# A change to a kernel

A Trainium2 kernel in raw Bass. Each change is traced through the code before it is run; then its result is given, and at the end why.

## The inputs

From the reference program:

~~~python
D_MODEL = 1024
BATCH = 1
SEQ = 128
DEPTH = 2
DEC_BATCH = 1
DEC_SEQ = 512
PAST_LEN = 128
GRID_W = 64
RET_HEADS = 4
RET_DK = 128
RET_DV = 256
RET_QK_W = RET_HEADS * RET_DK
RET_V_W = RET_HEADS * RET_DV
RET_CHUNK = 128
NA_HEADS = 8
NA_DH = 64
NA_W = NA_HEADS * NA_DH
NA_WIN_H = 8
NA_WIN_W = 16
Q_BLOCK = 128
D_FF = -(-8 * D_MODEL // (3 * 256)) * 256
ROPE_BASE = 10000.0
EPS = 1e-6
IN_WIDTHS = (RET_QK_W, RET_QK_W, RET_V_W, RET_V_W, NA_W, NA_W, NA_W)
IN_WIDTH = sum(IN_WIDTHS)
kernel_name = 'hybrid_retention_natten_diffusion_step'
_drawn_inputs = setup_inputs
def setup_inputs(seed: int = 0) -> dict:
    key = jax.random.key(seed)
    ks = jax.random.split(key, 24)
    f32 = jnp.float32
    nrm = lambda k, shape, s: jax.random.normal(k, shape, f32) * s
    gamma0 = 1.0 - 2.0 ** (-5.0 - np.arange(RET_HEADS, dtype=np.float32))
    logit0 = jnp.asarray(np.log(gamma0 / (1.0 - gamma0)), f32)
    return {
        'x_prompt': nrm(ks[0], (BATCH, SEQ, D_MODEL), 1.0),
        'x_sample': nrm(ks[1], (DEC_BATCH, DEC_SEQ, D_MODEL), 1.0),
        'cache_na_k': nrm(ks[2], (DEC_BATCH, DEPTH, PAST_LEN, NA_HEADS, NA_DH), 1.0),
        'cache_na_v': nrm(ks[3], (DEC_BATCH, DEPTH, PAST_LEN, NA_HEADS, NA_DH), 1.0),
        'state_ret': nrm(ks[4], (DEC_BATCH, DEPTH, 2, RET_HEADS, RET_DK, RET_DV), 0.5),
        'c': nrm(ks[5], (DEC_BATCH, D_MODEL), 1.0),
        'c_ctx': nrm(ks[6], (D_MODEL,), 1.0),
        'w_ada': nrm(ks[7], (DEPTH, D_MODEL, 6 * D_MODEL), 0.5 * D_MODEL ** -0.5),
        'b_ada': nrm(ks[8], (DEPTH, 6 * D_MODEL), 0.01),
        'norm_pre_mix': 1.0 + nrm(ks[9], (DEPTH, D_MODEL), 0.05),
        'norm_post_mix': 1.0 + nrm(ks[10], (DEPTH, D_MODEL), 0.05),
        'norm_pre_ffn': 1.0 + nrm(ks[11], (DEPTH, D_MODEL), 0.05),
        'norm_post_ffn': 1.0 + nrm(ks[12], (DEPTH, D_MODEL), 0.05),
        'w_in': nrm(ks[13], (DEPTH, D_MODEL, IN_WIDTH), D_MODEL ** -0.5),
        'ret_decay_logit': logit0[None, None, :] + nrm(ks[14], (DEPTH, 2, RET_HEADS), 0.1),
        'ret_gn_gain': 1.0 + nrm(ks[15], (DEPTH, RET_V_W), 0.05),
        'na_rpb': nrm(ks[16], (DEPTH, NA_HEADS, 2 * NA_WIN_H - 1, 2 * NA_WIN_W - 1), 0.02),
        'w_ret_out': nrm(ks[17], (DEPTH, RET_V_W, D_MODEL), RET_V_W ** -0.5),
        'w_na_out': nrm(ks[18], (DEPTH, NA_W, D_MODEL), NA_W ** -0.5),
        'w_gate': nrm(ks[19], (DEPTH, D_MODEL, 2 * D_MODEL), D_MODEL ** -0.5),
        'w_o': nrm(ks[20], (DEPTH, D_MODEL, D_MODEL), D_MODEL ** -0.5),
        'w_ffn_gate': nrm(ks[21], (DEPTH, D_MODEL, D_FF), D_MODEL ** -0.5),
        'w_ffn_up': nrm(ks[22], (DEPTH, D_MODEL, D_FF), D_MODEL ** -0.5),
        'w_ffn_down': nrm(ks[23], (DEPTH, D_FF, D_MODEL), D_FF ** -0.5),
    }
def setup_inputs(seed=0):
    import zlib
    import numpy as np
    out = dict(_drawn_inputs(seed))
    spreads = {}
    factors = {'norm_post_ffn': 2.787, 'na_rpb': 45.981}
    for name, (base, spread) in spreads.items():
        noise = np.random.default_rng([zlib.crc32(name.encode()), seed]).standard_normal(out[name].shape)
        drawn = base * np.exp(spread * noise) if base else spread * noise
        out[name] = __import__('jax').numpy.asarray(drawn.astype(out[name].dtype))
    for name, factor in factors.items():
        out[name] = (out[name] * factor).astype(out[name].dtype)
    return out
~~~

## The kernel

This version passes the check below. Parts that the changes do not touch are left out, as marked.

~~~python
from contextlib import ExitStack, contextmanager
import numpy as np
import concourse.bass as bass
from concourse import mybir
P = 128
D = 1024
KD = D // P
NS, NP_ = 512, 128
T = NS + NP_
HALF = T // 2
DEPTH = 2
RH, DV = 4, 256
NPAIR = 4
GW, GR = 64, 8
WIN = 16
# ... lines 16 to 22 stand in the diff
OPEN = 1
K_SCALE = P ** -0.5
# ... lines 25 to 31 left out
N_PRE_MIX, N_POST_MIX, N_PRE_FFN, N_POST_FFN, GN, B_ADA = (KD * i for i in range(6))
SH1, SC1, G1, SH2, SC2, G2 = (KD * i for i in range(6))
BLOCKS = [(0, 2, 0), (0, 3, 1), (1, 3, 1), (2, 2, 2)]
# ... lines 35 to 41 left out
class Tally:
    def __init__(self, step=1):
        self.step, self.count, self.loops = step, 0, []
    def add(self, n=1):
        self.count += n * self.step
    def value(self, more=0):
        v = self.count + more * self.step
        for i, per in self.loops:
            v = i * per + v
        return v
# ... lines 52 to 55 left out
    def uses(self, back=0):
        v = (self.count - back) // 2
        for i, per in self.loops:
            assert per % 2 == 0
            v = i * (per // 2) + v
        return v
# ... lines 62 to 79 left out
class Slabs(Tally):
    def slot(self):
        return self.count % 2
    def uses(self):
        v = self.count // 2
        for i, per in self.loops:
            assert per % 2 == 0
            v = i * (per // 2) + v
        return v
@contextmanager
def loop(eng, trips, tallies):
    before = {t: t.count for t in tallies}
    with eng.Fori(0, trips) as i:
        for t, per in tallies.items():
            t.loops.append((i, per * t.step))
        yield i
    for t, per in tallies.items():
        assert t.count - before[t] == per * t.step, (per, (t.count - before[t]) / t.step)
        t.loops.pop()
        t.count = before[t] + trips * per * t.step
def build(nc, x_in, w_main, w_down, w_ada, params, decay, state_in, ctx_k, ctx_v, strips, cvec,
# ... lines 101 to 103 left out
    with ctx:
# ... lines 105 to 110 left out
        def fixed(name, shape, dt=F32):
            n = int(np.prod(shape[1:])) * (2 if dt in (F16,) else 4)
            t = at(name, shape, top[0], dt)
            top[0] += -(-n // 32) * 32
            return t
        def sem(name):
            return ctx.enter_context(nc.semaphore(name))
        hmh = fixed("hmh", [P, KD, T], F32R)
        hml = fixed("hml", [P, KD, T], F32R)
        raw = [fixed(f"raw{s}", [P, SLAB]) for s in range(2)]
        wh = [fixed(f"wh{s}", [P, SLAB], F32R) for s in range(2)]
        wl = [fixed(f"wl{s}", [P, SLAB], F32R) for s in range(2)]
        rope = fixed("rope", [P, 2, NS])
        rel = fixed("rel", [P, RELW], F16)
        pos = fixed("pos", [P, 2, NS], F16)
        mask = fixed("mask", [P, 896], F16)
# ... lines 127 to 134 stand in the diff
        lgh = fixed("lgh", [P, 3])
        gainh = fixed("gainh", [P, 2])
        zh = fixed("zh", [P, 2])
        cv = fixed("cv", [P, KD, 2])
        cs = fixed("cs", [P, KD, 2])
        mod = fixed("mod", [P, 6 * KD, 2])
        am1 = fixed("am1", [P, KD, 2])
        am2 = fixed("am2", [P, KD, 2])
        gm1 = fixed("gm1", [P, KD, 2])
        gm2 = fixed("gm2", [P, KD, 2])
# ... lines 145 to 148 left out
        Z = top[0]
        class Map:
            def __init__(self, start):
                self.p = Z + start
            def __call__(self, name, shape, dt=F32):
                n = int(np.prod(shape[1:])) * (2 if dt in (F16,) else 4)
                t = at(name, shape, self.p, dt)
                self.p += -(-n // 32) * 32
                assert self.p <= room, (name, self.p, room)
                return t
        B = KD * T * 4
# ... lines 160 to 179 left out
        pst = r1("pst", [P, 2, NS])
        r1.p = pst_at
# ... lines 182 to 189 stand in the diff
        n0 = Map(B)
        yna = n0("yna", [P, NPAIR, T])
        nva = n0.p
        nvh = n0("nvh", [P, 5, NS], F32R); nvl = n0("nvl", [P, 5, NS], F32R)
# ... lines 194 to 204 stand in the diff
        gate4 = m1("gate4", [P, 4, T]); mtmp = m1("mtmp", [P, T])
        m2 = Map(0); m2.p = m1.p
# ... lines 207 to 216 stand in the diff
        scratch_b.append(Map(2 * B)("ff_b", [P, 2, T]))
        unit = [ctx.enter_context(nc.psum_tensor(f"unit{i}", [P, 2, 512], F32)) for i in range(2)]
        sc = [ctx.enter_context(nc.psum_tensor(f"sc{i}", [P, 512], F32)) for i in range(2)]
        tp = [ctx.enter_context(nc.psum_tensor(f"tp{i}", [P, 512], F32)) for i in range(2)]
# ... lines 221 to 227 stand in the diff
        unit_hi, const_in, const_set, ada_used, cs_ready, mod_ready = sems("unit_hi const_in const_set ada_used cs_ready mod_ready")
        d_in, d_hi, d_lo = sems("d_in d_hi d_lo")
        sq_ready, sq_used, rstd_ready, xt_ready, f_ready, hm_ready = sems("sq_ready sq_used rstd_ready xt_ready f_ready hm_ready")
        osq_ready, ssq_added, accg_ready, xn_ready, x_saved, x_back = sems("osq_ready ssq_added accg_ready xn_ready x_saved x_back")
        lg_e, lg_z, lgh_ready, dexp_ready, swap_ready, roped, qk_hi, qk_ready = sems("lg_e lg_z lgh_ready dexp_ready swap_ready roped qk_hi qk_ready")
        qd_full, qd_hi, qd_ready, s0_in, s0_hi, s0_ready = sems("qd_full qd_hi qd_ready s0_in s0_hi s0_ready")
        sc_ready, p_full, p_hi, p_ready, kt_ready, kz_hi, kz_ready = sems("sc_ready p_full p_hi p_ready kt_ready kz_hi kz_ready")
        st_psum, st_ready, st_saved, ysq_ready, yret_ready = sems("st_psum st_ready st_saved ysq_ready yret_ready")
        yr_hi, yr_ready, merged_ready, yn_hi, yn_ready, m_hi, m_ready = sems("yr_hi yr_ready merged_ready yn_hi yn_ready m_hi m_ready")
        ck_in, ck_hi, ck_ready, cv_in, cv_hi, cv_ready, strip_in, strip_used = sems("ck_in ck_hi ck_ready cv_in cv_hi cv_ready strip_in strip_used")
        nsc_ready, s_ready, e_ready, t_ready, pt_hi, pt_ready, pt_used = sems("nsc_ready s_ready e_ready t_ready pt_hi pt_ready pt_used")
        nkst_ready, nvst_ready, nk_saved, nv_saved, y_saved = sems("nkst_ready nvst_ready nk_saved nv_saved y_saved")
# ... lines 240 to 243 left out
        def wait_constants(engine):
            engine.wait_ge(const_in, 16 * 6)
            for s_ in (st_saved, nk_saved, nv_saved):
                engine.wait_ge(s_, 16)
        def carry(engine):
            engine.sem_inc(carried, 1)
# ... lines 250 to 253 left out
        def row(ap):
            if len(ap.shape) == 3:
                return ap.rearrange("a p n -> (a p) n")
            return ap.rearrange("a p b n -> (a p) b n")
# ... lines 258 to 274 stand in the diff
            for to, of in ((par_all[:, :, :], params), (ident[:, :], ident_in), (rope[:, :, :], rope_in),
                           (rel[:, :], rel_in), (pos[:, :, :], pos_in), (mask[:, :], mask_in)):
                g.dma_start(to, of).then_inc(const_in, 16)
# ... lines 278 to 295 stand in the diff
                with loop(g, RH, {heads: 1}) as h:
                    g.wait_ge(s0_ready, heads.value() + OPEN)
                    carry(g)
                    g.dma_start(s0r[:, :, :], row(state_in[bass.ds(l * RH + h, 1), :, :, :])).then_inc(s0_in, 16)
                    g.wait_ge(st_ready, heads.value(1))
                    carry(g)
# ... lines 302 to 309 stand in the diff
                    g.dma_start(ckr[:, :], row(ctx_k[bass.ds(l * NPAIR + p, 1), :, :])).then_inc(ck_in, 16)
                    g.wait_ge(strip_used, pairs.value() + OPEN)
                    carry(g)
                    g.dma_start(strip[:, :, :], row(strips[bass.ds(l * NPAIR + p, 1), :, :, :])).then_inc(strip_in, 16)
                    g.wait_ge(nkst_ready, pairs.value(1))
# ... lines 315 to 323 stand in the diff
                g.dma_start(x[:, :, :], x_keep).then_inc(x_back, 16)
                g.wait_ge(ssq_added, lay.value() * 2 * KD + KD + OPEN)
                carry(g)
                with loop(g, FB, {downs: 1}) as i:
                    g.wait_ge(d_lo, downs.value() + OPEN)
                    carry(g)
                    g.dma_start(draw[:, :, :],
                                w_down[bass.ds(l * FB + i, 1), :, :].rearrange("a p (k n) -> (a p) k n", k=2)).then_inc(d_in, 16)
                    downs.add()
                lay.add()
            g.wait_ge(xn_ready, 2 * DEPTH * KD)
            g.dma_start(x_out, x[:, :, :]).then_inc(y_saved, 16)
            g.wait_ge(st_saved, 16 * DEPTH * RH + 16)
            g.wait_ge(nk_saved, 16 * DEPTH * NPAIR + 16)
            g.wait_ge(nv_saved, 16 * DEPTH + 16)
            g.wait_ge(y_saved, 16)
        @block.tensor
# ... lines 341 to 347 stand in the diff
                return pe.matmul(out, a[1], b[0], start=False, stop=last)
            def linear(w, acts, chunks, wait_chunk=None):
                u = U.take()
                for k in range(chunks):
                    if wait_chunk:
                        wait_chunk(k)
                    a, n, f, z = w(k), HALF, k == 0, k == chunks - 1
                    xs = [[t[:, k, h * n:(h + 1) * n] for t in acts] for h in range(2)]
                    for h in range(2):
                        pe.matmul(u[:, h, 0:n], a[0], xs[h][0], start=f, stop=False)
                        pe.matmul(u[:, h, 0:n], a[0], xs[h][1], start=False, stop=False)
                    for h in range(2):
                        mm = pe.matmul(u[:, h, 0:n], a[1], xs[h][0], start=False, stop=z)
                U.give(mm)
# ... lines 362 to 377 left out
            def stats(sq):
                u = U.take()
                for c in range(KD):
                    pe.wait_ge(sq_ready, sqs.value(c + 1))
                    for h in range(2):
                        mm = pe.matmul(u[:, h, 0:HALF], ones[:, :], sq[:, c % 2, h * HALF:(h + 1) * HALF],
                                       start=c == 0, stop=c == KD - 1)
                    if c < KD - 2:
                        mm.then_inc(sq_used, 1)
                U.give(mm)
                sqs.add(KD)
            def total(ssq, which):
                pe.wait_ge(ssq_added, which + OPEN)
                u = U.take()
                for h in range(2):
                    mm = pe.matmul(u[:, h, 0:HALF], ones[:, :], ssq[:, h * HALF:(h + 1) * HALF], start=True, stop=True)
# ... lines 394 to 413 stand in the diff
                    for hh in range(2):
                        w, _, _ = slab(256, KD)
                        linear(w(0), (hmh, hml), KD, hm_wait(0) if hh == 0 else None)
# ... lines 417 to 419 left out
                        pe.transpose(tp[0][:, 0:P], ks[:, NS:T], ident[:, :]).then_inc(kt_ready, 1)
# ... lines 421 to 459 left out
                        for h in range(2):
                            for c in range(2):
                                mm = pe.matmul(u[:, h, 0:HALF], ones[:, :], y[:, c, h * HALF:(h + 1) * HALF],
# ... lines 463 to 466 left out
                        for h in range(2):
                            for c in range(2):
                                mm = pe.matmul(u[:, h, 0:HALF], ones[:, :], sq2[:, c, h * HALF:(h + 1) * HALF],
# ... lines 470 to 482 stand in the diff
                carry(pe)
                with loop(pe, NPAIR // 2, {U: 8, S: 2, pairs: 2}) as pp:
                    for ph_ in range(2):
                        w, _, _ = slab(256, KD)
# ... lines 487 to 490 left out
                        pe.wait_ge(ck_ready, pairs.value(1) + OPEN)
# ... lines 492 to 531 left out
                        for v in range(12):
# ... lines 533 to 538 left out
                            if v >= 2:
                                mm = weigh(v - 2, ou)
# ... lines 541 to 543 left out
                        for t in range(5):
                            mm = pe.transpose(u[:, t // 4, t % 4 * P:(t % 4 + 1) * P], o[:, t, :], ident[:, :])
# ... lines 546 to 559 stand in the diff
                        linear(w(0), (mh, ml), KD, (lambda k: pe.wait_ge(m_ready, lay.value() * KD + k + 1)) if n == 0 else None)
                        linear(w(1), (mh, ml), KD)
                total(scratch_a[0], lay.value() * 2 * KD + KD)
                stats(scratch_a[2])
                def gate_up(first=False):
                    for n in range(2):
                        w, _, _ = slab(256, KD)
                        linear(w(0), (hmh, hml), KD, hm_wait(1) if first and n == 0 else None)
                        linear(w(1), (hmh, hml), KD)
# ... lines 569 to 576 left out
                with loop(pe, (FB - 1) // 2, {U: 24, S: 4, downs: 2}):
                    gate_up()
                    down(0)
                    gate_up()
                    down(1)
# ... lines 582 to 588 stand in the diff
            U = Units(act, unit, unit_ready, unit_free)
            S = Slabs()
            lay, heads, pairs, sqs, hms, downs, hids, osq = (Tally() for _ in range(8))
            def split():
                U.wait_all_done()
                n = S.slot()
                act.wait_ge(raw_in[n], (S.uses() + 1) * 16)
                act.activation(wh[n][:, :], raw[n][:, :], ACT.Copy).then_inc(w_hi[n], 1)
                S.add()
# ... lines 598 to 624 left out
            for c in squares(scratch_b[2]):
# ... lines 626 to 641 stand in the diff
                        act.wait_ge(lgh_ready, heads.value(1))
                        act.activation(dst[:, :], dst[:, :], ACT.Exp)
# ... lines 644 to 715 left out
                for n in range(2):
# ... lines 717 to 721 left out
                    if n == 0:
                        act.wait_ge(nv_saved, lay.value() * 16 + 16)
                    act.activation(nvst[:, cols], u[:, 0, 0:256], ACT.Copy).then_inc(nvst_ready, 1)
# ... lines 725 to 729 left out
                with loop(act, NPAIR // 2, {U: 8, S: 2, pairs: 2}) as pp:
                    for ph_ in range(2):
# ... lines 732 to 737 stand in the diff
                            U.add()
                        split()
                        act.wait_ge(ck_in, pairs.value(1) * 16)
# ... lines 741 to 743 left out
                        for v in range(11):
                            if v < 10:
                                n = width(v)
                                act.wait_ge(s_ready, pairs.value() * 10 + v + 1)
# ... lines 748 to 761 left out
                act.drain()
                for c in range(NPAIR):
                    act.activation(ynh[:, c, :], yna[:, c, :], ACT.Copy).then_inc(yn_hi, 1)
                for J in range(2):
                    for n in range(2):
                        for c in range(2):
                            u = U.get()
                            U.release(act.activation(halves(gate4[:, 2 * n + c, :]), u[:, :, 0:HALF], ACT.Sigmoid))
# ... lines 770 to 775 stand in the diff
                    act.wait_ge(merged_ready, lay.value() * 2 * KD + KD + c + 1)
                    act.activation(mh[:, c, :], merged[:, c, :], ACT.Copy).then_inc(m_hi, 1)
                act.wait_ge(m_ready, lay.value() * KD + KD)
                with loop(act, 2, {U: 4, S: 2, osq: 4}) as i:
                    for n in range(4):
                        u = U.get()
                        if n >= 2:
                            act.wait_ge(ssq_added, osq.value(n - 1) + OPEN)
                        elif n == 0:
                            act.wait_ge(ssq_added, osq.value() + OPEN)
# ... lines 786 to 799 left out
                def gate_up(buf):
                    for n in range(2):
                        u = U.get()
                        U.release(act.activation(halves(sig[:, :]), u[:, :, 0:HALF], ACT.Silu))
                        U.add()
                        U.wait_released(1)
                        act.activation(hidh[:, buf, n, :], hid[:, :], ACT.Copy).then_inc(hid_hi, 1)
                        split()
# ... lines 808 to 819 left out
                for c in range(KD):
# ... lines 821 to 828 left out
                    a.then_inc(accg_ready, 1)
# ... lines 830 to 833 left out
                hids.add(2 * FB)
                lay.add()
        @block.vector
# ... lines 837 to 843 stand in the diff
                dve.tensor_tensor(wl[n][:, :], raw[n][:, :], f32(wh[n][:, :]), ALU.subtract).then_inc(w_lo[n], 1)
                S.add()
            def lo(out, full, hi):
                return dve.tensor_tensor(out, full, f32(hi), ALU.subtract)
            def wait_hi():
                his.add()
                dve.wait_ge(unit_hi, his.value())
# ... lines 851 to 872 left out
            def sum_squares(sq, ssq, n):
                for c in range(n):
                    dve.drain()
                    dve.wait_ge(osq_ready, osq.value(c + 1))
                    dve.tensor_tensor(ssq[:, :], ssq[:, :], sq[:, c % 2, :], ALU.add).then_inc(ssq_added, 1)
                osq.add(n)
            def layer_constants(l):
                dve.tensor_copy(par[:, :], flat(par_all[:, bass.ds(l, 1), :]))
                dve.tensor_copy(lt[:, 5, :], flat(decay_all[:, bass.ds(l, 1), :]))
                dve.drain()
# ... lines 883 to 889 stand in the diff
                dve.drain()
                dve.tensor_tensor(lt[:, 2, :], lt[:, 0, :], lt[:, 2, :], ALU.mult)
                dve.drain()
                dve.tensor_tensor(lt[:, 3, :], lt[:, 2, :], lt[:, 2, :], ALU.mult)
                dve.drain()
                dve.tensor_scalar(lt[:, 4, :], lt[:, 3, :], 1.0 / 15, None, ALU.mult)
                for n in (13, 11, 9, 7, 5, 3):
                    dve.drain()
                    dve.scalar_tensor_tensor(out=lt[:, 4, :], in0=lt[:, 4, :], scalar=1.0 / n, in1=lt[:, 3, :], op0=ALU.add, op1=ALU.mult)
                dve.drain()
                dve.scalar_tensor_tensor(out=lt[:, 4, :], in0=lt[:, 4, :], scalar=1.0, in1=lt[:, 2, :], op0=ALU.add, op1=ALU.mult)
                dve.tensor_scalar(lt[:, 5, :], lt[:, 5, :], 0.0, None, ALU.min)
# ... lines 902 to 925 stand in the diff
                    for hh in range(2):
                        head = hp * 2 + hh
                        dve.drain()
# ... lines 929 to 931 left out
                        dve.drain()
                        dve.tensor_scalar(lgh[:, 2:3], lgh[:, 1:2], -1.0, None, ALU.mult)
                        dve.drain()
# ... lines 935 to 1009 left out
                for c in range(KD):
                    dve.wait_ge(yr_hi, lay.value() * KD + c + 1)
                    lo(yrl[:, c, :], yret[:, c, :], yrh[:, c, :]).then_inc(yr_ready, 1)
                with loop(dve, KD // 2, {U: 4, S: 2}) as j:
                    U.add(2)
                    split()
                    for c in range(2):
                        u = U.get()
                        U.wait_released(2)
                        a = dve.tensor_tensor(flat(merged[:, bass.ds(j * 2 + c, 1), :]).rearrange("p (a b) -> p a b", a=2),
# ... lines 1020 to 1025 stand in the diff
                a.then_inc(merged_ready, KD)
                for n in range(2):
# ... lines 1028 to 1039 left out
                with loop(dve, NPAIR // 2, {U: 8, S: 2, pairs: 2, his: 4}):
                    for _ in range(2):
# ... lines 1042 to 1049 left out
                        for v in range(11):
# ... lines 1051 to 1063 left out
                            if v < 10:
# ... lines 1065 to 1070 left out
                                if v >= 2:
                                    dve.wait_ge(t_ready, pairs.value() * 10 + v - 1)
# ... lines 1073 to 1075 left out
                            if v >= 1:
                                j = (v - 1) % 5
                                n = KIND_W[BLOCKS[j][2]] + P if j < 4 else P
                                dve.wait_ge(pt_hi, pairs.value() * 10 + v)
                                lo(ptl[:, (v - 1) % 2, 0:n], tp[(v - 1) % 2][:, 0:n], pth[:, (v - 1) % 2, 0:n]).then_inc(pt_ready, 1)
# ... lines 1081 to 1086 stand in the diff
                                          rs[:, 0:4, :].unsqueeze(3).broadcast_to([P, 4, 2, 64]), ALU.mult)
                        U.release(dve.tensor_tensor(o[:, 4, :].rearrange("p (h n) -> p h n", h=2),
                                                    u[:, 1, 0:P].rearrange("p (h n) -> p h n", h=2),
                                                    rs[:, 4, :].unsqueeze(2).broadcast_to([P, 2, 64]), ALU.mult))
                        U.add()
                        pairs.add()
                for c in range(NPAIR):
                    dve.wait_ge(yn_hi, lay.value() * NPAIR + c + 1)
                    lo(ynl[:, c, :], yna[:, c, :], ynh[:, c, :]).then_inc(yn_ready, 1)
                for J in range(2):
                    for n in range(2):
                        U.add(2)
                        split()
                    for c in range(4):
                        dve.drain()
                        u = U.get()
                        U.wait_released(4)
                        U.release(dve.tensor_tensor(halves(mtmp[:, :]), u[:, :, 0:HALF], halves(gate4[:, c, :]), ALU.mult))
                        dve.drain()
# ... lines 1106 to 1111 stand in the diff
                    dve.wait_ge(m_hi, lay.value() * KD + c + 1)
                    lo(ml[:, c, :], merged[:, c, :], mh[:, c, :]).then_inc(m_ready, 1)
                dve.memset(scratch_a[0][:, :], 0.0)
                with loop(dve, 2, {U: 4, S: 2, osq: 4}):
                    for n in range(2):
                        U.add(2)
                        sum_squares(scratch_a[2], scratch_a[0], 2)
                        split()
                inverse_root(scratch_a[1])
                dve.wait_ge(x_back, (lay.value() + 2) * 16)
# ... lines 1122 to 1128 stand in the diff
                        u = U.get()
                        U.wait_released(1)
                        U.release(dve.tensor_tensor(halves(hid[:, :]), u[:, :, 0:HALF], halves(sig[:, :]), ALU.mult))
# ... lines 1132 to 1138 stand in the diff
                    lo(dwl[:, :, :], draw[:, :, :], dwh[:, :, :]).then_inc(d_lo, 1)
                def down(first=False):
                    dve.drain()
# ... lines 1142 to 1150 left out
                    a = dve.memset(mix[:, c, :], 0.0)
                dve.memset(scratch_b[0][:, :], 0.0)
# ... lines 1153 to 1165 stand in the diff
    K, N = w.shape
    return w.reshape(K // P, P, N // cols, cols).transpose(2, 1, 0, 3).reshape(N // cols, P, K // P * cols)
def feature_major(v):
    return np.swapaxes(v.reshape(*v.shape[:-1], KD, P), -1, -2)
def main_slabs(w_in, w_gate, w_ret_out, w_na_out, w_o, w_fg, w_fu):
    q, k, v, g, nq, nk, nv = np.split(w_in, np.cumsum([512, 512, 1024, 1024, 512, 512]), axis=1)
    parts = []
# ... lines 1173 to 1182 left out
    for J in range(2):
# ... lines 1184 to 1217 left out
def kernel(**inputs):
# ... lines 1219 to 1221 left out
    arrays = {}
    by_column = v["x_sample"][0].reshape(GR, GW, D).transpose(1, 0, 2).reshape(NS, D)
    arrays["x"] = np.concatenate([by_column, v["x_prompt"][0]], 0).T.reshape(KD, P, T).transpose(1, 0, 2)
    mains = [main_slabs(*(v[n][l] for n in ("w_in", "w_gate", "w_ret_out", "w_na_out", "w_o", "w_ffn_gate", "w_ffn_up")))
# ... lines 1226 to 1236 stand in the diff
    arrays["strips"] = window_strips(v["na_rpb"])
    arrays["cvec"] = np.stack([feature_major(v["c"][0]), feature_major(v["c_ctx"])], -1)
    arrays.update(constants())
# ... lines 1240 to 1243 left out
        arrays[name] = np.ascontiguousarray(arrays[name])
        args.append(nc.dram_tensor(name, arrays[name].shape, mybir.dt.from_np(arrays[name].dtype), kind="ExternalInput").ap())
# ... lines 1246 to 1255 left out
~~~

## The check

Each version is built for the chip and then run in the instruction-level simulator with its race detector on. The run must end, and the outputs must be finite and agree with the reference within bounds. A version can fail by a data race, a semaphore race, a deadlock, NaN or inf, wrong values, a read of memory that it has not written, or a refusal by the build. The simulator fills memory that was never written with NaN and refuses most reads of bytes that still belong to an earlier tile. The race detector takes semaphore waits and drains, with what follows from them, as order. Queue order serves between TensorE's matmuls and transposes, except in the row-tile case below; on another engine it does not order a compute instruction's write after an earlier compute instruction's read, whatever the distance. It also counts as data races, when nothing orders them, two engines on one PSUM bank and 32-partition quadrant, reads included; two matmuls from different row tiles of one tiling mode into one bank and quadrant; and two Pool instructions in which different Q7 cores both read or both write the same 16 partitions, the cores being counted from each operand's start partition. A wait on an engine's compute instruction covers its earlier compute instructions. Most reads of SBUF or PSUM bytes last written under another tensor's name are refused, padding included.

## Change 1, to the kernel above

~~~diff
--- before.py
+++ after.py
@@ -16,7 +16,9 @@
 DFF = 2816
 FB = DFF // 256
 SLAB = 2048
-ADA = 6 * D // 256
+ADA_A, ADA_B = 2 * KD, 4 * KD
+ADA = ADA_A + ADA_B
+RING = 4
 MAIN = 58
 NPAR = 5 * KD + 6 * KD
 EPS = 1e-6
@@ -127,8 +129,8 @@
         zpos = fixed("zpos", [P, 2])
         ident = fixed("ident", [P, P])
         ones = fixed("ones", [P, P])
-        par_all = fixed("par_all", [P, DEPTH, NPAR])
-        decay_all = fixed("decay_all", [P, DEPTH, 2 * RH])
+        par_all = fixed("par_all", [P, DEPTH + 1, NPAR])
+        decay_all = fixed("decay_all", [P, DEPTH + 1, 2 * RH])
         par = fixed("par", [P, NPAR])
         lg = fixed("lg", [P, 2 * RH])
         lt = fixed("lt", [P, 6, 2 * RH])
@@ -182,8 +184,6 @@
         sq2 = r1("sq2", [P, 2, T])
         r2 = Map(kz_at)
         kz = r2("kz", [P, 2, P]); kzh = r2("kzh", [P, 2, P], F32R); kzl = r2("kzl", [P, 2, P], F32R)
-        a0 = Map(2 * B)
-        ada = [a0(f"ada{s}", [P, KD, 256]) for s in range(4)]
         m0 = Map(2 * B)
         yrh = m0("yrh", [P, KD, T], F32R); yrl = m0("yrl", [P, KD, T], F32R)
         gate = m0("gate", [P, 2, T])
@@ -194,11 +194,15 @@
         nqh = n0("nqh", [P, T], F32R); nql = n0("nql", [P, T], F32R)
         nkh = n0("nkh", [P, T], F32R); nkl = n0("nkl", [P, T], F32R)
         ckr = n0("ckr", [P, P]); ckh = n0("ckh", [P, P], F32R); ckl = n0("ckl", [P, P], F32R)
+        cvr_at = n0.p - Z
+        nkst = Map(cvr_at)("nkst", [P, P])
         cvr = n0("cvr", [P, NS]); cvh = n0("cvh", [P, NS], F32R); cvl = n0("cvl", [P, NS], F32R)
         bias = n0("bias", [P, BIASW]); strip = n0("strip", [P, 2, 384])
         s = n0("s", [P, 2, NS])
         pth = n0("pth", [P, 2, NS], F32R); ptl = n0("ptl", [P, 2, NS], F32R)
-        o = n0("o", [P, 5, P]); nkst = n0("nkst", [P, P]); nvst = n0("nvst", [P, NS])
+        nvst = Map(n0.p - Z)("nvst", [P, NS])
+        o = n0("o", [P, 5, P])
+        ada = [n0(f"ada{i}", [P, KD, P]) for i in range(RING)]
         m1 = Map(B)
         m1.p = nva
         ynh = m1("ynh", [P, NPAIR, T], F32R); ynl = m1("ynl", [P, NPAIR, T], F32R)
@@ -207,10 +211,10 @@
         mh = m2("mh", [P, KD, T], F32R); ml = m2("ml", [P, KD, T], F32R)
         f0 = Map(2 * B)
         hidh = f0("hidh", [P, 2, 2, T], F32R); hidl = f0("hidl", [P, 2, 2, T], F32R)
+        scratch_b = [f0(f"{n}_b", [P, T]) for n in ("ssq", "rstd")] + [f0("sq_b", [P, 2, T])]
         draw = f0("draw", [P, 2, D])
         dwh = f0("dwh", [P, 2, D], F32R); dwl = f0("dwl", [P, 2, D], F32R)
         sig = f0("sig", [P, T]); hid = f0("hid", [P, T])
-        scratch_b = [f0(f"{n}_b", [P, T]) for n in ("ssq", "rstd")] + [f0("sq_b", [P, 2, T])]
         f1 = Map(2 * B)
         scratch_a = [f1(f"{n}_a", [P, T]) for n in ("ssq", "rstd")] + [f1("sq_a", [P, 2, T]), f1("ff_a", [P, 2, T])]
         assert f1.p <= m1.p
@@ -221,7 +225,7 @@
         def sems(names):
             return [sem(n) for n in names.split()]
         raw_in, w_hi, w_lo = ([sem(f"{n}{i}") for i in range(2)] for n in ("raw_in", "w_hi", "w_lo"))
-        ada_in = [sem(f"ada_in{i}") for i in range(4)]
+        ada_in = [sem(f"ada_in{i}") for i in range(RING)]
         unit_ready = sem("unit_ready")
         carried = sem("carried")
         unit_free = [sem(f"unit_free{i}") for i in range(2)]
@@ -258,17 +262,46 @@
         STREAMS = ((0, slice(0, NS)), (1, slice(NS, T)))
         @block.sync
         def _(sp):
-            split = Tally()
-            with loop(sp, DEPTH * MAIN // 2 + 1, {split: 1}) as i:
-                for n in range(2):
-                    sp.wait_ge(w_lo[n], split.value() + OPEN)
-                    sp.dma_start(raw[n][:, :], row(w_main[bass.ds(i * 2 + n, 1), :, :])).then_inc(raw_in[n], 16)
-                split.add()
+            S = Slabs()
+            rounds = Tally()
+            def main(i, n):
+                sp.wait_ge(w_lo[n], S.uses() + OPEN)
+                sp.dma_start(raw[n][:, :], row(w_main[bass.ds(i, 1), :, :])).then_inc(raw_in[n], 16)
+                S.add()
+            def ada_round(first):
+                for n in range(RING):
+                    sp.wait_ge(ada_used, rounds.value() * RING + n + 1)
+                    sp.dma_start(ada[n][:, :, :], w_ada[bass.ds(first + n, 1), :, :].rearrange("a p (k n) -> (a p) k n", k=KD))\
+                      .then_inc(ada_in[n], 16)
+                rounds.add()
+            for n in range(2):
+                main(n, n)
+            with loop(sp, ADA_A // RING, {rounds: 1}) as i:
+                ada_round(i * RING)
+            with loop(sp, DEPTH, {S: MAIN, rounds: ADA // RING}) as l:
+                with loop(sp, 6, {S: 2}) as i:
+                    for n in range(2):
+                        main(l * MAIN + i * 2 + n + 2, n)
+                sp.wait_ge(yret_ready, (l + 1) * RH)
+                with loop(sp, KD // 2, {S: 2, rounds: 2}) as i:
+                    for n in range(2):
+                        main(l * MAIN + i * 2 + n + 14, n)
+                        ada_round(l * ADA + i * 2 * RING + n * RING + ADA_A)
+                with loop(sp, 3, {S: 2}) as i:
+                    for n in range(2):
+                        main(l * MAIN + i * 2 + n + 22, n)
+                for n in range(6):
+                    main(l * MAIN + n + 28, n % 2)
+                    if n < ADA_A // RING:
+                        ada_round(l * ADA + ADA + n * RING)
+                with loop(sp, 13, {S: 2}) as i:
+                    for n in range(2):
+                        main(l * MAIN + i * 2 + n + 34, n)
         @block.gpsimd
         def _(g):
-            for s_ in (*unit_free, *w_lo, accg_ready, ada_used, s0_ready, ck_ready, strip_used, ssq_added,
-                       d_lo):
+            for s_ in (*unit_free, *w_lo, s0_ready, ck_ready, strip_used, ssq_added, d_lo):
                 g.sem_inc(s_, OPEN)
+            g.sem_inc(ada_used, RING)
             g.memset(ones[:, :], 1.0).then_inc(const_set, 1)
             g.memset(epsc[:, :], EPS).then_inc(const_set, 1)
             g.dma_start(x[:, :, :], x_in).then_inc(x_back, 16)
@@ -278,18 +311,8 @@
             g.dma_start(cv[:, :, :], cvec).then_inc(st_saved, 16)
             g.dma_start(decay_all[:, :, :], decay).then_inc(nk_saved, 16)
             g.dma_start(zpos[:, :], zpos_in).then_inc(nv_saved, 16)
-            lay, used, heads, pairs, downs = Tally(), Tally(), Tally(), Tally(), Tally()
-            with loop(g, DEPTH, {lay: 1, used: ADA, heads: RH, pairs: NPAIR, downs: FB}) as l:
-                g.wait_ge(accg_ready, lay.value() * KD + OPEN)
-                carry(g)
-                with loop(g, ADA // 4, {used: 4}) as i:
-                    for n in range(4):
-                        g.wait_ge(ada_used, used.value() + OPEN)
-                        carry(g)
-                        g.dma_start(ada[n][:, :, :],
-                                    w_ada[bass.ds(l * ADA + i * 4 + n, 1), :, :].rearrange("a p (k n) -> (a p) k n", k=KD))\
-                         .then_inc(ada_in[n], 16)
-                    used.add(4)
+            lay, heads, pairs, downs = (Tally() for _ in range(4))
+            with loop(g, DEPTH, {lay: 1, heads: RH, pairs: NPAIR, downs: FB}) as l:
                 g.wait_ge(hm_ready, lay.value() * 2 * KD + KD)
                 carry(g)
                 g.dma_start(x_keep, x[:, :, :]).then_inc(x_saved, 16)
@@ -302,8 +325,12 @@
                     g.dma_start(row(state_out[bass.ds(l * RH + h, 1), :, :, :]), st[:, :, :]).then_inc(st_saved, 16)
                     heads.add()
                 g.wait_ge(merged_ready, lay.value() * 2 * KD + KD)
+                g.wait_ge(nk_saved, pairs.value() * 16 + 16)
                 carry(g)
                 g.dma_start(cvr[:, :], row(ctx_v[bass.ds(l, 1), :, :])).then_inc(cv_in, 16)
+                g.wait_ge(nvst_ready, lay.value() * 2 + 2)
+                carry(g)
+                g.dma_start(row(v_out[bass.ds(l, 1), :, :]), nvst[:, :]).then_inc(nv_saved, 16)
                 with loop(g, NPAIR, {pairs: 1}) as p:
                     g.wait_ge(ck_ready, pairs.value() + OPEN)
                     carry(g)
@@ -315,9 +342,6 @@
                     carry(g)
                     g.dma_start(row(k_out[bass.ds(l * NPAIR + p, 1), :, :]), nkst[:, :]).then_inc(nk_saved, 16)
                     pairs.add()
-                g.wait_ge(nvst_ready, lay.value() * 2 + 2)
-                carry(g)
-                g.dma_start(row(v_out[bass.ds(l, 1), :, :]), nvst[:, :]).then_inc(nv_saved, 16)
                 g.wait_ge(merged_ready, lay.value() * 2 * KD + 2 * KD)
                 g.wait_ge(x_saved, lay.value() * 16 + 16)
                 carry(g)
@@ -341,7 +365,7 @@
         def _(pe):
             U = Units(pe, unit, unit_ready, unit_free)
             S = Slabs()
-            lay, ada_n, heads, pairs, sqs, downs, hids = (Tally() for _ in range(7))
+            lay, rounds, heads, pairs, sqs, downs = (Tally() for _ in range(6))
             def product(out, a, b, first, last):
                 pe.matmul(out, a[0], b[0], start=first, stop=False)
                 pe.matmul(out, a[0], b[1], start=False, stop=False)
@@ -394,20 +418,20 @@
                 U.give(mm)
             pe.wait_ge(const_set, 2)
             wait_constants(pe)
+            def ada_chunk(slot, chunk):
+                pe.wait_ge(ada_in[slot], rounds.value(1) * 16)
+                for k in range(KD):
+                    mm = pe.matmul(tp[0][:, bass.ds(chunk * 2, 2)], ada[slot][:, k, :], cs[:, k, :], start=k == 0, stop=k == KD - 1)
+                mm.then_inc(ada_used, 1)
+                if slot == RING - 1:
+                    rounds.add()
             stats(scratch_b[2])
             pe.wait_ge(cs_ready, 1)
-            per_layer = {U: 236, S: MAIN, lay: 1, ada_n: ADA // 4, heads: RH, pairs: NPAIR, sqs: 2 * KD, downs: FB, hids: FB}
+            with loop(pe, ADA_A // RING, {rounds: 1}) as i:
+                for n in range(RING):
+                    ada_chunk(n, i * RING + n)
+            per_layer = {U: 236, S: MAIN, lay: 1, rounds: ADA // RING, heads: RH, pairs: NPAIR, sqs: 2 * KD, downs: FB}
             with loop(pe, DEPTH, per_layer) as l:
-                with loop(pe, ADA // 4, {ada_n: 1}) as i:
-                    for n in range(4):
-                        pe.wait_ge(ada_in[n], ada_n.value(1) * 16)
-                        for c in range(2):
-                            out = tp[0][:, bass.ds(i * 16 + (n * 4 + c * 2), 2)]
-                            for k in range(KD):
-                                mm = pe.matmul(out, ada[n][:, k, c * P:(c + 1) * P], cs[:, k, :],
-                                               start=k == 0, stop=k == KD - 1)
-                        mm.then_inc(ada_used, 1)
-                    ada_n.add()
                 def hm_wait(part):
                     return lambda k: pe.wait_ge(hm_ready, lay.value() * 2 * KD + part * KD + k + 1)
                 with loop(pe, RH // 2, {U: 20, S: 6, heads: 2}):
@@ -470,13 +494,18 @@
                                                start=c == 0, stop=c == 1)
                         U.give(mm)
                         heads.add()
-                with loop(pe, KD // 2, {U: 4, S: 2}) as j:
+                with loop(pe, KD // 2, {U: 4, S: 2, rounds: 2}) as j:
+                    def ada_pair(n):
+                        for slot in (n * 2 % RING, n * 2 % RING + 1):
+                            ada_chunk(slot, j * 8 + n * 2 + slot % 2)
                     w, _, _ = slab(256, KD)
-                    linear(w(0), (hmh, hml), KD)
-                    linear(w(1), (hmh, hml), KD)
+                    for n in range(2):
+                        linear(w(n), (hmh, hml), KD)
+                        ada_pair(n)
                     w, _, _ = slab(256, KD)
-                    linear(w(0), (yrh, yrl), KD, lambda k: pe.wait_ge(yr_ready, lay.value() * KD + k + 1))
-                    linear(w(1), (yrh, yrl), KD)
+                    for n in range(2):
+                        linear(w(n), (yrh, yrl), KD, (lambda k: pe.wait_ge(yr_ready, lay.value() * KD + k + 1)) if n == 0 else None)
+                        ada_pair(2 + n)
                 for _ in range(2):
                     values()
                 pe.wait_ge(cv_ready, lay.value(1))
@@ -546,14 +575,16 @@
                         U.give(mm)
                         pairs.add()
                 for J in range(2):
-                    for _ in range(2):
+                    for n in range(2):
                         w, _, _ = slab(256, KD)
-                        linear(w(0), (hmh, hml), KD)
-                        linear(w(1), (hmh, hml), KD)
+                        for c in range(2):
+                            linear(w(c), (hmh, hml), KD)
+                            ada_chunk((2 * n + c) % RING, 8 * J + 2 * n + c)
                     w, _, _ = slab(512, NPAIR)
                     for c in range(4):
                         linear(w(c), (ynh, ynl), NPAIR,
                                (lambda k: pe.wait_ge(yn_ready, lay.value() * NPAIR + k + 1)) if J == 0 and c == 0 else None)
+                        ada_chunk(c, 8 * J + 4 + c)
                 with loop(pe, 2, {U: 4, S: 2}):
                     for n in range(2):
                         w, _, _ = slab(256, KD)
@@ -582,7 +613,6 @@
                 down(0)
                 total(scratch_b[0], lay.value() * 2 * KD + 2 * KD)
                 stats(scratch_b[2])
-                hids.add(FB)
                 lay.add()
         @block.scalar
         def _(act):
@@ -626,16 +656,16 @@
                 pass
             wait_constants(act)
             act.activation(cs[:, :, :], cv[:, :, :], ACT.Silu).then_inc(cs_ready, 1)
+            act.wait_ge(lg_z, 1)
+            act.activation(lt[:, 0, :], lt[:, 1, :], ACT.Exp, scale=-1.0).then_inc(lg_e, 1)
             for n in range(2):
                 act.wait_ge(raw_in[n], 16)
                 act.activation(wh[n][:, :], raw[n][:, :], ACT.Copy).then_inc(w_hi[n], 1)
                 S.add()
             per_layer = {U: 236, S: MAIN, lay: 1, heads: RH, pairs: NPAIR, sqs: 2, hms: 2 * KD, downs: FB, hids: 2 * FB, osq: 2 * KD}
             with loop(act, DEPTH, per_layer) as l:
-                act.wait_ge(lg_z, lay.value() * 2 + 1)
-                act.activation(lt[:, 0, :], lt[:, 1, :], ACT.Exp, scale=-1.0).then_inc(lg_e, 1)
                 root(scratch_b[1])
-                act.wait_ge(mod_ready, lay.value(1))
+                act.wait_ge(mod_ready, lay.value() * 2 + 1)
                 modulated(scratch_b[2], scratch_b[3], am1, SH1)
                 with loop(act, RH // 2, {U: 20, S: 6, heads: 2}):
                     for hh in range(2):
@@ -732,6 +762,7 @@
                         for to, scale in ((nqh, -Q_SCALE), (nkh, 1.0)):
                             u = U.get()
                             if scale == 1.0:
+                                act.wait_ge(cv_ready, lay.value(1))
                                 act.wait_ge(nk_saved, pairs.value() * 16 + 16)
                                 act.activation(nkst[:, :], u[:, 1, 192:HALF], ACT.Copy).then_inc(nkst_ready, 1)
                             hi_of_unit(halves(to[:, :]), u[:, :, 0:HALF], scale)
@@ -770,6 +801,9 @@
                         split()
                     U.add(4)
                     split()
+                act.wait_ge(lg_z, lay.value() * 2 + 3)
+                act.activation(lt[:, 0, :], lt[:, 1, :], ACT.Exp, scale=-1.0).then_inc(lg_e, 1)
+                act.wait_ge(mod_ready, lay.value() * 2 + 2)
                 act.wait_ge(nk_saved, pairs.value() * 16 + 16)
                 act.wait_ge(nv_saved, lay.value(1) * 16 + 16)
                 for c in range(KD):
@@ -837,7 +871,7 @@
         def _(dve):
             U = Units(dve, unit, unit_ready, unit_free)
             S = Slabs()
-            lay, heads, pairs, hms, downs, hids, osq, his = (Tally() for _ in range(8))
+            lay, heads, pairs, hms, downs, hids, osq, his, consts, ada_done = (Tally() for _ in range(10))
             def split():
                 n = S.slot()
                 dve.wait_ge(w_hi[n], S.uses() + 1)
@@ -883,7 +917,7 @@
                 dve.tensor_scalar(lt[:, 2, :], lt[:, 5, :], -1.0, None, ALU.mult)
                 dve.drain()
                 dve.tensor_tensor(lt[:, 1, :], lt[:, 5, :], lt[:, 2, :], ALU.max).then_inc(lg_z, 1)
-                dve.wait_ge(lg_e, lay.value(1))
+                dve.wait_ge(lg_e, consts.value(1))
                 dve.tensor_scalar(lt[:, 2, :], lt[:, 0, :], 2.0, None, ALU.add)
                 dve.drain()
                 dve.reciprocal(lt[:, 2, :], lt[:, 2, :])
@@ -902,24 +936,26 @@
                 dve.drain()
                 dve.scalar_tensor_tensor(out=lg[:, :], in0=lt[:, 4, :], scalar=-2.0, in1=lt[:, 5, :], op0=ALU.mult, op1=ALU.add)\
                    .then_inc(lg_z, 1)
-                dve.wait_ge(ada_used, lay.value(1) * ADA + OPEN)
-                n = 6 * KD
-                dve.tensor_tensor(mod[:, :, :], tp[0][:, 0:2 * n].rearrange("p (c s) -> p c s", s=2),
-                                  par[:, B_ADA:B_ADA + n].unsqueeze(2).broadcast_to([P, n, 2]), ALU.add)
+                consts.add()
+                modulation(0, ADA_A, ADA_A, ((am1, SC1, N_PRE_MIX, 1.0),))
+            def modulation(first, n, used, parts):
+                ada_done.add(used)
+                dve.wait_ge(ada_used, ada_done.value() + RING)
+                dve.tensor_tensor(mod[:, first:first + n, :], tp[0][:, 0:2 * n].rearrange("p (c s) -> p c s", s=2),
+                                  par[:, B_ADA + first:B_ADA + first + n].unsqueeze(2).broadcast_to([P, n, 2]), ALU.add)
                 dve.drain()
-                for out, part, gain, plus in ((am1, SC1, N_PRE_MIX, 1.0), (gm1, G1, N_POST_MIX, 0.0),
-                                              (am2, SC2, N_PRE_FFN, 1.0), (gm2, G2, N_POST_FFN, 0.0)):
+                for out, part, gain, plus in parts:
                     a = dve.scalar_tensor_tensor(out=out[:, :, :], in0=mod[:, part:part + KD, :], scalar=plus,
                                                  in1=par[:, gain:gain + KD].unsqueeze(2).broadcast_to([P, KD, 2]),
                                                  op0=ALU.add, op1=ALU.mult)
                 a.then_inc(mod_ready, 1)
             wait_constants(dve)
+            layer_constants(0)
             split()
             split()
             per_layer = {U: 236, S: MAIN, lay: 1, heads: RH, pairs: NPAIR, hms: 2 * KD, downs: FB, hids: 2 * FB,
-                         osq: 2 * KD, his: 2 * RH + 4 + 2 * NPAIR}
+                         osq: 2 * KD, his: 2 * RH + 4 + 2 * NPAIR, consts: 1, ada_done: ADA}
             with loop(dve, DEPTH, per_layer) as l:
-                layer_constants(l)
                 inverse_root(scratch_b[1])
                 modulate(scratch_b[2], scratch_b[3], scratch_b[1])
                 with loop(dve, RH // 2, {U: 20, S: 6, heads: 2, his: 4}) as hp:
@@ -1020,6 +1056,8 @@
                                               u[:, :, 0:HALF], halves(gate[:, c, :]), ALU.mult)
                         U.release(a)
                     split()
+                modulation(ADA_A, ADA_B, ADA_B, ((gm1, G1, N_POST_MIX, 0.0), (am2, SC2, N_PRE_FFN, 1.0),
+                                                 (gm2, G2, N_POST_FFN, 0.0)))
                 dve.drain()
                 for k_, at_ in enumerate(KIND_AT):
                     a = dve.memset(bias[:, at_ + KIND_W[k_]:at_ + KIND_W[k_] + P], 0.0)
@@ -1081,6 +1119,7 @@
                         dve.reciprocal(rsum[:, :], sums[:, :])
                         dve.drain()
                         u = U.get()
+                        dve.wait_ge(nv_saved, lay.value(1) * 16 + 16)
                         rs = rsum[:, :].rearrange("p (h j) -> p j h", h=2)
                         dve.tensor_tensor(o[:, 0:4, :].rearrange("p j (h n) -> p j h n", h=2),
                                           u[:, 0, :].rearrange("p (j h n) -> p j h n", j=4, h=2),
@@ -1106,6 +1145,8 @@
                         dve.tensor_tensor(merged[:, J * 4 + c, :], merged[:, J * 4 + c, :], mtmp[:, :], ALU.add)\
                            .then_inc(merged_ready, 1)
                     split()
+                dve.drain()
+                layer_constants(l + 1)
                 dve.wait_ge(nk_saved, pairs.value() * 16 + 16)
                 dve.wait_ge(nv_saved, lay.value(1) * 16 + 16)
                 for c in range(KD):
@@ -1122,7 +1163,7 @@
                 residual(scratch_a[1], 0)
                 inverse_root(scratch_a[1])
                 modulate(scratch_a[2], scratch_a[3], scratch_a[1])
-                def gate_up(buf):
+                def gate_up(buf, defer=False):
                     for n in range(2):
                         U.add()
                         dve.drain()
@@ -1132,7 +1173,8 @@
                         hids.add()
                         dve.wait_ge(hid_hi, hids.value())
                         lo(hidl[:, buf, n, :], hid[:, :], hidh[:, buf, n, :]).then_inc(hid_ready, 1)
-                        split()
+                        if n == 0 or not defer:
+                            split()
                 def down_split():
                     downs.add()
                     dve.wait_ge(d_hi, downs.value())
@@ -1153,13 +1195,14 @@
                 down_split()
                 with loop(dve, (FB - 1) // 2, {U: 24, S: 4, downs: 2, hids: 4}):
                     for buf in (1, 0):
-                        gate_up(buf)
+                        gate_up(buf, defer=True)
                         down()
+                        split()
                         down_split()
                 down()
                 sum_squares(scratch_b[2], scratch_b[0], KD)
                 inverse_root(scratch_b[1])
-                dve.wait_ge(accg_ready, lay.value(1) * KD + OPEN)
+                dve.wait_ge(accg_ready, lay.value(1) * KD)
                 residual(scratch_b[1], 1)
                 lay.add()
 def slabs_of(w, cols):
@@ -1226,11 +1269,14 @@
              for l in range(DEPTH)]
     arrays["w_main"] = np.concatenate(mains + [mains[0][:2]], 0)
     arrays["w_down"] = v["w_ffn_down"].reshape(DEPTH * FB, 2, P, D).transpose(0, 2, 1, 3).reshape(DEPTH * FB, P, 2 * D)
-    arrays["w_ada"] = np.concatenate([slabs_of(v["w_ada"][l], 256) for l in range(DEPTH)], 0)
-    arrays["params"] = np.concatenate(
+    adas = [slabs_of(v["w_ada"][l], P) for l in range(DEPTH)]
+    arrays["w_ada"] = np.concatenate(adas + [adas[0][:ADA_A]], 0)
+    params = np.concatenate(
         [feature_major(v[n]) for n in ("norm_pre_mix", "norm_post_mix", "norm_pre_ffn", "norm_post_ffn", "ret_gn_gain")]
         + [v["b_ada"].reshape(DEPTH, 6 * KD, P).transpose(0, 2, 1)], -1).transpose(1, 0, 2)
-    arrays["decay"] = np.broadcast_to(v["ret_decay_logit"].reshape(1, DEPTH, 2 * RH), (P, DEPTH, 2 * RH))
+    arrays["params"] = np.concatenate([params, params[:, :1]], 1)
+    decay = v["ret_decay_logit"].reshape(1, DEPTH, 2 * RH)
+    arrays["decay"] = np.broadcast_to(np.concatenate([decay, decay[:, :1]], 1), (P, DEPTH + 1, 2 * RH))
     arrays["state"] = v["state_ret"][0].transpose(0, 2, 3, 1, 4).reshape(DEPTH * RH, P, 2, DV)
     arrays["ctx_k"] = v["cache_na_k"][0].transpose(0, 2, 3, 1).reshape(DEPTH * NPAIR, P, P)
     arrays["ctx_v"] = v["cache_na_v"][0].reshape(DEPTH, P, NS)
~~~

### Trace

1. Hunks in order.
- Constants: ADA_A = 16, ADA_B = 32, ADA = 48 chunks of 128 columns, RING = 4.
- `par_all`, `decay_all` gain a third row.
- `ada` moves from 2B to the end of `n0`; `nkst` is laid on `cvr`, `nvst` on `o`.
- `scratch_b` moves ahead of `draw` in `f0`.
- `ada_in` has RING semaphores.
- SP issues the main slabs and ada rounds in one unrolled order (`raw_in`, `w_lo`, `ada_used`, `yret_ready`).
- Pool: no ada loads, `ada_used` opened by 4, `accg_ready` not opened; `cvr` load waits `nk_saved`; `v_out` store goes before the pairs.
- PE: `ada_chunk` into `tp[0]`, spread over the merge and J sections.
- ACT: the lg exp moves; new waits on `cv_ready`, `mod_ready`, `lg_z`.
- DVE: `modulation` in two parts, `layer_constants(l + 1)` after J, wait on `nv_saved` before `o`, deferred split in the FFN, `accg_ready` threshold without OPEN.
- Host arrays: `w_ada`, `params`, `decay` extended.

2. Host indices. `w_ada` has 2·48+16 = 112 slabs. The largest index at l=1 is 48+48+12+3 = 111. The B loads reach l·48+24+4+16+3 = l·48+47. `w_main` has 118; the SP reaches 58+34+25 = 117. In bounds.

3. Do SP's slab counts match? 2 initially, then per layer 12+8+6+6+26 = 58 = MAIN. `S.uses()` for count 2 and 3 gives 1, so the wait is `w_lo` ≥ 2: OPEN plus one split. Rounds: 8+4 = 12 = 48/4. PE: two rounds in each of four j trips, two in each J, 12 again. Matches.

4. Can SP and PE block each other? PE uses slabs 0-11 in retention, 12-19 in the merge, 20-21 for values, 22-25 in the pairs, 26-31 in J. SP has issued 0-13 before `sp.wait_ge(yret_ready, (l + 1) * RH)`. Then main 14 waits for the split of slab 12, round 0 is free, and PE eats it during slab 12; main 15 and round 1 serve slab 13. Middle trip: main 16 waits for the split of 14, which precedes PE's use of 14, and round 2 serves slab 14. In J, main 28 waits for the split of 26, r0 serves 26-27; r1 serves 28; main 31 follows r2, which waits for r1 used at slab 28; r3 follows r2's use at slabs 29-30, and main 32 follows r3. The split of 32 comes after slab 30's units, and r2's use needs nothing from that split. No cycle.

5. `ada_used` thresholds: round r, slot n waits 4r+n+1 with 4 opened, so slot n's previous use is complete. DVE waits 16+4 = 20 first, then 52, then 68 in layer 0; PE's increments plus 4 reach exactly these. `lg_z` reaches 3 on the first half of `layer_constants(1)`, and ACT waits `lay * 2 + 3` = 3. `lg_e` is awaited at `consts.value(1)` = 1, then 2. `mod_ready`: 1, 2, 3; ACT waits 1, 2, then 3. These close.

6. `tp[0]`. B chunks occupy columns 0-63, A chunks 0-31, each group of 8 matmuls finished before the next starts, so clearing the bank's bits costs nothing (the Trainium skill's PSUM page: `first_mm` clears bits, not data). DVE's B read precedes its pair work, whose `s_ready` feeds the probabilities PE transposes into `tp[0]`. A chunks follow PE's last `weigh`, whose operands ACT and DVE took out of `tp`. The exact PE wait lines are left out.

7. Early constants. `layer_constants(l + 1)` overwrites `par`, `lg`, `am1` and mod 0-15 after a drain. The second half uses `gm1`, `am2`, `gm2` and SH2, which are not among them. Closed.

8. FFN deferral. DVE's `down()` needs PE's down products, which need `hid_ready` and `d_lo` but not the postponed slab. The split then follows. PE's next gate_up needs it only afterwards. No cycle.

9. Layout, as offsets from `nva` (= B+10240 past Z). `nvh`, `nvl`: 5·512·4 = 10240 each, to 20480. `nqh, nql, nkh, nkl`: 2560 each, to 30720. `ckr, ckh, ckl`: 512 each, to 32256. Hence `cvr_at` is 32256 and `nkst` covers [32256, 32768). `ada` begins past bias, strip, s, pth, ptl and o: 32256+6144+4·BIASW+3072+4096+8192+2560 = 56320+4·BIASW. BIASW and `room` come from lines left out, so the space total cannot be formed.

10. The second map starts at `m1.p = nva`: `ynh`, `ynl` 10240 each, to 20480; `gate4` 10240, to 30720; `mtmp` 2560, covering [30720, 33280); `mh` [33280, 53760), `ml` [53760, 74240). `ml` can meet `ada`, but DVE writes it after `modulation` has waited for every A chunk. `mh` ends below `ada`. Those close.

11. `nvst` on `o`: ACT writes it after `nv_saved`, Pool stores it after `nvst_ready`, and DVE writes `o` only after `dve.wait_ge(nv_saved, lay.value(1) * 16 + 16)`, 32 in layer 0 (16 opened by the `zpos` load). Closed.

12. `nkst` on `cvr`: ACT waits `cv_ready` before the first write, and the next layer's `cvr` load waits `nk_saved`. Closed against `cvr`. Does another buffer on these bytes wait for the store? By steps 9 and 10, `mtmp` [30720, 33280) holds all of `nkst` [32256, 32768), on all 128 partitions.

13. Last pair of layer 0 (p = 3). ACT copies into `nkst` with `then_inc(nkst_ready, 1)`; Pool waits 4 and issues `g.dma_start(row(k_out[...]), nkst[:, :]).then_inc(nk_saved, 16)`, which brings `nk_saved` to 80. DVE in J writes `tensor_tensor(halves(mtmp[:, :]), u[:, :, 0:HALF], halves(gate4[:, c, :]), ALU.mult)` on its first c. Its waits there are the unit semaphore, ACT's releases and the slab splits. `dve.wait_ge(nk_saved, pairs.value() * 16 + 16)`, value 80, stands after both J trips.

14. Is there an indirect path? ACT's in-pair wait at p = 3 is 3·16+16 = 64, covering stores 0 to 2 only; its wait for 80 comes after J. PE does not print a wait on `nk_saved`. SP waits only `w_lo`, `ada_used` and `yret_ready`. Pool waits for `nk_saved` again only in the next layer's `cvr` load. Issuing the store is not its completion: the Trainium skill's DMA page makes the full semaphore count the only sign. Before the change `nkst` lay after `o`, far above `mtmp`, and the waits after J protected `mh` and `ml`. The moved buffer has left that protection, so the suspicion stands.

15. Remaining place: ada rounds wait only `yret_ready`, and the last `st` store could be in flight; the retention map is left out, so nothing is claimed.

16. Weighing: counts, indices, the ring and the deadlock questions close. The k_out store of the last pair reads `nkst` while DVE's `mtmp` write to the same SBUF bytes has no order against it. The missing edge does not depend on timing, so the race detector should report it in layer 0's J section. Forecast: a data race.

Verdict before the run: it fails with a data race (chance of passing: 6 in 100).

### Result

The version failed with a data race.

~~~text
RaceCondition: Single-core race (core 0)
WRITE(mtmp_145) without proper synchronization with prior op READ(nkst_127) that updates nk_saved to 80, but this WRITE only waited on nk_saved >= 64. The prior op is SDMA packets on SWDGE queue 0 (qPoolDynamic) engines 0,1,2,3,4,5,6,7,8,9,10,11,12,13,14,15 (#32 on engine 0).
Prior Instruction I-820 :  PL DMACopy out=[dt.float32@k_out_set:R[Pool_tmp_804][[128, 128], [1, 128]], R64[Pool_bcreg1_lo:Pool_bcreg1_hi]] in=[dt.float32@nkst_127_set:[[128, 128], [1, 128]], R64[Pool_bcreg1_lo:Pool_bcreg1_hi]] queue=qPoolDynamic mode=Copy oob_is_err=True cce_op=AluOpType.bypass single_packet=False ant_dge_precooked=False  update:S[nk_saved]+=16
Current Instruction I-8308 : DVE TensorTensor wait:S[unit_free1]>=R[DVE_tmp_8305] out=[dt.float32@mtmp_145_set:[[640, 128], [1, 640]]] in=[dt.float32@unit1_set:[[1024, 128], [512, 2], [1, 320]], dt.float32@gate4_144_set:[[2560, 128], [1, 640]]] op=AluOpType.mult  update:S[unit_free1]++1
~~~

## Trying a fix

Step 13 found this fault: I-820 is the fourth pair's `nkst` store, raising `nk_saved` to 80; I-8308 is DVE's `mtmp` write, covered only to 64. The `nkst` move set it off. DVE must wait for 80 before J; the `mh` wait comes too late.

~~~diff
--- before.py
+++ after.py
@@ -1133,4 +1133,5 @@
                     dve.wait_ge(yn_hi, lay.value() * NPAIR + c + 1)
                     lo(ynl[:, c, :], yna[:, c, :], ynh[:, c, :]).then_inc(yn_ready, 1)
+                dve.wait_ge(nk_saved, pairs.value() * 16 + 16)
                 for J in range(2):
                     for n in range(2):
~~~

After the pair loop `pairs.value()` is 4, then 8, so the wait asks for 80, then 144, which covers all four stores before any `mtmp` write. Pool issues the last store after `nkst_ready` and needs nothing from J, so no cycle arises. The next store follows this wait through the next layer's work. No bytes move. A later fault, in the FFN layout or layer 1, could still have been hidden. Chance of passing: 83 in 100.

The patched version passed the check.

The run confirms the forecast: no deadlock, and no second fault in the FFN layout or layer 1. The patched version was not run on a chip. The wait cures the fault by ordering the write after the store. It gives up the overlap of the last store with DVE's first J splits and products; the splits did not need that order. DVE's wait for the same count after J stays and is now redundant. No other printed place needs the same mending.

## Why change 1 failed

The deciding rule is in the code and the message: an engine's write over a DMA's source must be ordered after that DMA, and here DVE was covered on `nk_saved` only to 64. The Trainium skill's DMA page says only the full count shows completion, so a late store on a chip could send `mtmp` values to `k_out`. How often is not run.

Before the change `nkst` lay behind `o`, above `mtmp` and above the end of `mh` at 53760. Of the writes to `mtmp`, `mh` and `ml` only those to `ml` could reach it, and DVE's wait after J came before them.

The trace in hindsight. The forecast was right. Steps 12 to 14 decided it: the overlap, 80 against 64, and the wait placed after J all match the message.

Step 1 calls SP's order unrolled, though most of it stands in loops. Step 4's "main 15 and round 1 serve slab 13" is false of main 15: that load brings slab 15 into slab 13's buffer after the split of 13, and only round 1 serves slab 13.

Step 14 has three false phrases. "The waits after J protected `mh` and `ml`" is false of `mh`, which ended below the old `nkst` and `nvst`. "Pool waits for `nk_saved` again only in the next layer's `cvr` load": Pool also waits 16·2·4+16 = 144 at the end. "PE does not print a wait on `nk_saved`": `wait_constants(pe)` waits for 16. Neither of these two waits orders the write after 80.

Step 15, "ada rounds wait only `yret_ready`", is false: each load also waits `ada_used`. Its doubt about the `st` store rests on a map left out; the patched version keeps `yret_ready` before those rounds, adds no `st_saved` wait, and passed. Step 6 partly rests on left-out PE waits, and step 9 formed no space total; the build did go through.

To carry over. When a buffer that a DMA store reads is moved onto other bytes, list every later tensor in the overlapping maps that covers the new bytes, and check that every engine's write to those bytes is ordered after the store's completion, for example by its own wait for the full count or through another engine's, since a wait placed for the old neighbours may now come too late.
